# A change to a kernel

A Trainium2 kernel in Tile. Each change is traced through the code before it is run; then its result is given, and at the end why.

## The inputs

From the reference program:

~~~python
D_MODEL = 1024
BATCH = 1
SEQ = 2048
DEPTH = 1
DEC_BATCH = 8
DEC_SEQ = 8
PAST_LEN = 2048
PAGE_SIZE = 128
H_RET = D_MODEL // 256
DK_RET = 128
DV_RET = 128
H_SB = D_MODEL // 128
D_SB = 64
RET_W = H_RET * DV_RET
SB_W = H_SB * D_SB
MIX_W = RET_W + SB_W
IN_W = 4 * RET_W + 3 * SB_W
D_FF = ((8 * D_MODEL // 3 + 127) // 128) * 128
CONV_W = 3
BLOCK = 128
ROPE_BASE = 10000.0
EPS = 1e-6
N_ADA = 6
SB_BIAS_INIT = -8.0
kernel_name = "hymba_retention_stickbreaking_convffn_step"
_drawn_inputs = setup_inputs
def setup_inputs(seed: int = 0) -> dict:
    key = jax.random.key(seed)
    ks = jax.random.split(key, 24)
    f32 = jnp.float32
    n_pages = PAST_LEN // PAGE_SIZE
    n_used = DEC_BATCH * n_pages
    n_phys = n_used + max(1, n_used // 4)
    def nrm(k, shape, s):
        return jax.random.normal(k, shape, f32) * s
    page_table = jax.random.permutation(ks[4], n_phys)[:n_used].reshape(DEC_BATCH, n_pages).astype(jnp.int32)
    return {
        'x_prompt': nrm(ks[0], (BATCH, SEQ, D_MODEL), 1.0),
        'x_sample': nrm(ks[1], (DEC_BATCH, DEC_SEQ, D_MODEL), 1.0),
        'cache_k_pages': nrm(ks[2], (DEPTH, n_phys, PAGE_SIZE, H_SB, D_SB), 1.0),
        'cache_v_pages': nrm(ks[3], (DEPTH, n_phys, PAGE_SIZE, H_SB, D_SB), 1.0),
        'page_table': page_table,
        'state_ret': nrm(ks[5], (DEPTH, DEC_BATCH, H_RET, DK_RET, DV_RET), 0.5),
        'state_conv': nrm(ks[6], (DEPTH, DEC_BATCH, CONV_W - 1, D_FF), 1.0),
        'c_prompt': nrm(ks[7], (BATCH, D_MODEL), 1.0),
        'c_sample': nrm(ks[8], (DEC_BATCH, D_MODEL), 1.0),
        'w_ada': nrm(ks[9], (DEPTH, D_MODEL, N_ADA * D_MODEL), 0.5 * D_MODEL ** -0.5),
        'b_ada': nrm(ks[10], (DEPTH, N_ADA * D_MODEL), 0.02),
        'norm_mix': 1.0 + nrm(ks[11], (DEPTH, D_MODEL), 0.02),
        'w_in': nrm(ks[12], (DEPTH, D_MODEL, IN_W), D_MODEL ** -0.5),
        'ret_gn': 1.0 + nrm(ks[13], (DEPTH, RET_W), 0.02),
        'sb_gn': 1.0 + nrm(ks[14], (DEPTH, SB_W), 0.02),
        'sb_bias': SB_BIAS_INIT + nrm(ks[23], (DEPTH, H_SB), 0.1),
        'w_out': nrm(ks[15], (DEPTH, MIX_W, D_MODEL), MIX_W ** -0.5),
        'norm_ffn': 1.0 + nrm(ks[16], (DEPTH, D_MODEL), 0.02),
        'w_up_gate': nrm(ks[17], (DEPTH, D_MODEL, D_FF), D_MODEL ** -0.5),
        'w_up_val': nrm(ks[18], (DEPTH, D_MODEL, D_FF), D_MODEL ** -0.5),
        'conv_w': nrm(ks[19], (DEPTH, CONV_W, D_FF), CONV_W ** -0.5),
        'conv_b': nrm(ks[20], (DEPTH, D_FF), 0.02),
        'w_down': nrm(ks[21], (DEPTH, D_FF, D_MODEL), D_FF ** -0.5),
        'norm_final': 1.0 + nrm(ks[22], (D_MODEL,), 0.02),
    }
def setup_inputs(seed=0):
    import zlib
    import numpy as np
    out = dict(_drawn_inputs(seed))
    spreads = {}
    factors = {'ret_gn': 8.0,
     'sb_gn': 8.0,
     'sb_bias': 7.2,
     'norm_ffn': 2.92,
     'conv_b': 8.0,
     'norm_final': 2.819}
    for name, (base, spread) in spreads.items():
        noise = np.random.default_rng([zlib.crc32(name.encode()), seed]).standard_normal(out[name].shape)
        drawn = base * np.exp(spread * noise) if base else spread * noise
        out[name] = __import__('jax').numpy.asarray(drawn.astype(out[name].dtype))
    for name, factor in factors.items():
        out[name] = (out[name] * factor).astype(out[name].dtype)
    return out
~~~

## The kernel

This version passes the check below. Parts that the changes do not touch are left out, as marked.

~~~python
import numpy as np
import concourse.bass as bass
from concourse import mybir
F32 = mybir.dt.float32
F32R = mybir.dt.float32r
I32 = mybir.dt.int32
AF = mybir.ActivationFunctionType
ALU = mybir.AluOpType
PSUM = bass.MemoryType.PSUM
DRAM = bass.MemoryType.DRAM
P = 128
D = 1024
KT = D // P
SEQ = 2048
NB = 4
TB = SEQ // NB
NT = TB // P
DB = 8
DS = 8
NS = DB * DS
HR = 4
HS = 8
DH = 64
IN_W = 3584
DFF = 2816
FT = DFF // P
PAST = 2048
PAGE = 128
NPG = PAST // PAGE
NPHYS = 160
EPS = 1e-6
SCALE = 0.125
RQ, RK, RV, RG, SQ, SK, SV = 0, 512, 1024, 1536, 2048, 2560, 3072
PARTS = [(0, 6), (6, 12), (12, 18), (18, 22)]
def _consts():
# ... lines 36 to 38 left out
    pos = np.concatenate([np.arange(SEQ), np.tile(PAST + np.arange(DS), DB)]).astype(f4)
# ... lines 40 to 46 left out
    def decays(c):
        idx = np.arange(c)
        diff = (idx[None, :] - idx[:, None]).astype(np.float64)
        qd = np.exp((idx + 1)[None, :] * lg[:, None])
        kd = np.exp((c - 1 - idx)[None, :] * lg[:, None])
        pre = np.where(diff[None] >= 0, np.exp(-(idx + 1)[None, :, None] * lg[:, None, None]), 0.0)
        return pre * dks, qd, kd * dks, np.exp(c * lg)
    decp, qdp, kdp, cdp = decays(P)
    decs, qds, kds, cds = decays(DS)
    ident = np.eye(P)
    dect = decp.transpose(1, 0, 2).reshape(P, HR * P)
    qdec = qdp.T
    kdec = kdp.T
    tok = np.arange(NS)
    same = (tok[:, None] // DS) == (tok[None, :] // DS)
    decT = np.zeros((P, HR, NS))
    for h in range(HR):
        decT[:NS, h] = np.where(same, decs[h][tok[:, None] % DS, tok[None, :] % DS], 0.0)
    qdecs = np.zeros((P, HR))
    qdecs[:NS] = qds[:, tok % DS].T
    kdecs = np.zeros((P, HR))
    kdecs[:NS] = kds[:, tok % DS].T
    rowmask = np.zeros((P, DB))
    rowmask[:NS] = (tok[:, None] // DS) == np.arange(DB)[None, :]
    r = np.arange(P)
    rh, rq = (r % 64) // DS, r % DS
    hm8 = (rh[:, None] == np.arange(HS)[None, :]).astype(np.float64)
    m8 = (np.arange(DS)[None, :] < rq[:, None]).astype(np.float64)
    gsum = (rq[:, None] == np.arange(DS)[None, :]).astype(np.float64)
    selb = np.zeros((P, P))
    selb[:HS] = np.arange(HS)[:, None] == rh[None, :]
    bo2 = np.zeros((P, 2))
    bo2[:64, 0] = 1
    bo2[64:, 1] = 1
    sel4 = np.zeros((P, P))
    sel4[0, :64] = sel4[2, :64] = 1
    sel4[1, 64:] = sel4[3, 64:] = 1
    fold = np.zeros((P, 9))
    for i in range(9):
        fold[i, i] = fold[9 + i, i] = fold[18, i] = 1
    selp = np.zeros((P, P))
    selp[0] = selp[9] = selp[18] = 1
    sels = np.zeros((P, NS))
    for t in range(NS):
        sels[1 + t // DS, t] = sels[10 + t // DS, t] = sels[18, t] = 1
    parts = dict(
        ident=ident, selb=selb, bo2=bo2, sel4=sel4, fold=fold, selp=selp, sels=sels,
        hm8=hm8, m8=m8, gsum=gsum, kdec=kdec, kdecs=kdecs, qdec=qdec, qdecs=qdecs, rowmask=rowmask,
        dect=dect, decs=decT.reshape(P, HR * NS),
    )
    off, cols, where = 0, [], {}
    for n, a in parts.items():
        where[n] = (off, a.shape[1])
        cols.append(a)
        off += a.shape[1]
    return rot, np.ascontiguousarray(np.concatenate(cols, 1).astype(f4)), where, [
        [float(v) for v in c] for c in (cdp, cds)
    ]
ROT, CON, WHERE, CDS = _consts()
C_SMALL = WHERE["dect"][0]
class _Stream:
    def __init__(self, gen, total):
        self.gen, self.total, self.got, self.live = gen, float(total), 0.0, True
    def step(self):
        try:
            got = next(self.gen)
        except StopIteration:
            self.live = False
            return True
        if got is None:
            return False
        self.got += got
        return True
def _weave(streams, until=None):
    while any(s.live for s in streams) and (until is None or until.live):
        for s in sorted((s for s in streams if s.live), key=lambda s: s.got / s.total):
            if s.step():
                break
        else:
            raise RuntimeError("streams wait for each other")
def body(tc, I, O):
# ... lines 128 to 131 left out
    def T(pl, shape, dt, tag):
        count[0] += 1
        return pl.tile(shape, dt, tag=tag, name=f"{tag}_{count[0]}")
    def tt(eng, o, a, b, op):
        eng.tensor_tensor(o, a, b, op)
    def f(ap):
        return ap.bitcast(F32)
    def dma(eng, o, i):
        eng.dma_start(f(o) if o.dtype == F32R else o, f(i) if i.dtype == F32R else i)
    def ld(o, i):
        dma(sp, o, i)
    def sv(o, i):
        dma(sp, o, i)
    def split(hi, lo, src, eng=dve):
        act.copy(hi, src)
        tt(eng, lo, src, f(hi), ALU.subtract)
# ... lines 148 to 153 left out
    dram_cm = tc.tile_pool(name="dram", bufs=1, space=DRAM)
    dram = dram_cm.__enter__()
    q_sc = [[T(dram, [2, P, TB], F32, f"q{g}{j}") for j in range(4)] for g in range(NB)]
    k_sc = [[T(dram, [2, P, TB], F32, f"k{g}{j}") for j in range(4)] for g in range(NB)]
    v_sc = [T(dram, [NT, P, HS, 2 * DH], F32, f"v{g}") for g in range(NB)]
    qs_sc = T(dram, [4, 2, P, NS], F32, "qs")
    ks_sc = T(dram, [4, 2, P, NS], F32, "ks")
# ... lines 161 to 175 left out
    cp_cm = tc.tile_pool(name="con", bufs=1)
# ... lines 177 to 179 left out
    c9_cm = tc.tile_pool(name="c9", bufs=1, side="right")
# ... lines 181 to 183 left out
    ld(c9[1:9, :], I["c_sample"])
    con = T(cp, [P, C_SMALL], F32, "con")
    ld(con, I["con"][:, 0:C_SMALL])
    def cc(n, p=P):
        o, w = WHERE[n]
        return con[:p, o : o + w]
    def load_c(pl, n, p=P):
        o, w = WHERE[n]
        t = T(pl, [p, w], F32, "c_" + n)
        ld(t, I["con"][:p, o : o + w])
        return t
    ident = cc("ident")
    coef = [T(cp, [P, KT, 9], F32, f"coef{i}") for i in range(4)]
    vecs = T(cp, [P, 108], F32, "vecs")
# ... lines 198 to 201 left out
    TILES = [(i, i * P, P) for i in range(NT)]
    V_NM, V_NF, V_CW, V_CB, V_SG = 0, 8, 16, 82, 104
    sm_cm = tc.tile_pool(name="small", bufs=3)
    wraw_cm = tc.tile_pool(name="wraw", bufs=2)
    whl_cm = tc.tile_pool(name="whl", bufs=6)
    wraw, whl, small = wraw_cm.__enter__(), whl_cm.__enter__(), sm_cm.__enter__()
    act_cm = tc.tile_pool(name="act", bufs=1)
    actp = act_cm.__enter__()
    acts = [T(actp, [P, 4, 2, TB + NS], F32R, f"act{i}") for i in range(2)]
    def psum_pools(nd, nz, na):
        cms = [
            tc.tile_pool(name="psd", bufs=nd, space=PSUM, reuse_waits="tile"),
            tc.tile_pool(name="psz", bufs=nz, space=PSUM, reuse_waits="tile"),
        ]
        if na:
            cms.append(tc.tile_pool(name="psa", bufs=na, space=PSUM))
        return cms, [c.__enter__() for c in cms]
    ps_cms, (psd, psz, psa) = psum_pools(4, 3, 1)
    def pd():
        return T(psd, [P, 512], F32, "d")
    def pz():
        return T(psz, [P, 512], F32, "z")
    def w_split(src, a, b, eng=dve):
        hi = T(whl, [P, a * b], F32R, "whl").rearrange("p (a b) -> p a b", a=a)
        lo = T(whl, [P, a * b], F32R, "whl").rearrange("p (a b) -> p a b", a=a)
        split(hi, lo, src, eng)
        return hi, lo
    def w_fm(src, c0):
        raw = T(wraw, [P, 2048], F32, "raw").rearrange("p (a b) -> p a b", a=8)
        ld(raw, src[:, c0 : c0 + 256].rearrange("(k p) c -> p k c", p=P))
        for m in range(2):
            yield w_split(raw[:, :, m * P : (m + 1) * P], 8, P)
    def w_rows(src, r0, n, c0, pl=None):
        for r in range(r0, r0 + n, 4):
            m = min(4, r0 + n - r)
            raw = T(pl or wraw, [P, 2048], F32, "raw").rearrange("p (a b) -> p a b", a=4)
            ld(
                raw[:, :m],
                src[r * P : (r + m) * P, c0 : c0 + 512].rearrange("(k p) c -> p k c", p=P),
            )
            yield r - r0, raw[:, :m]
    def w_tm(src, r0, n, c0):
        for r, raw in w_rows(src, r0, n, c0):
            for q in range(0, raw.shape[1], 2):
                yield r + q, w_split(raw[:, q : q + 2], 2, 512)
    def mm3(ps, s, m, start, stop):
        (sh, sl), (mh, ml) = s, m
        pe.matmul(ps, sh, mh, start=start, stop=False)
        pe.matmul(ps, sh, ml, start=False, stop=False)
        pe.matmul(ps, sl, mh, start=False, stop=stop)
    def tok_mm(ps, x, w, start, stop):
        if isinstance(x, tuple):
            mm3(ps, x, w, start, stop)
        else:
            pe.matmul(ps, x, w[0], start=start, stop=False)
            pe.matmul(ps, x, w[1], start=False, stop=stop)
    def fold(ps, n, pl):
        if n == P:
            return ps
        s = T(pl, [P, 512], F32, "hf")[:n]
        act.copy(s, ps[n : 2 * n])
        tt(dve, s, ps[:n], s, ALU.add)
        return s
    def side_by_side(x):
        return x.rearrange("p c n -> p (c n)")
    def act_rows(k, tile, smp):
        i, o, n = tile
        if i == NT:
            return side_by_side(smp[:, k])
        return acts[k // 4][:, k % 4, 0, o : o + n], acts[k // 4][:, k % 4, 1, o : o + n]
    def chunks(t):
        return [(0, 512)] if t == 512 else [(0, 288), (288, 576)]
    def fm_banks(t):
        return [(pd() if c0 == 0 else pz(), c0, c1) for c0, c1 in chunks(t)]
    def fm_chunk(wt, acts, ps, c0, c1, ks=range(KT)):
        for k in ks:
            a = acts[k // 4][:, k % 4]
            mm3(ps, (wt[0][:, k, :], wt[1][:, k, :]), (a[:, 0, c0:c1], a[:, 1, c0:c1]), k == 0, k == KT - 1)
    def dense_fm(wt, acts, t):
        out = fm_banks(t)
        for k in range(KT):
            a = acts[k // 4][:, k % 4]
            for ps, c0, c1 in out:
                mm3(
                    ps[:, : c1 - c0], (wt[0][:, k, :], wt[1][:, k, :]), (a[:, 0, c0:c1], a[:, 1, c0:c1]),
                    k == 0, k == KT - 1,
                )
        return out
    def by_tile(tiles, k0, n):
        order = [(k, tile) for k in range(k0, k0 + 2) for tile in tiles]
        return sorted(order, key=lambda kt: kt[1]) if k0 == n - 2 else order
# ... lines 293 to 305 left out
    def fm_tiles(src, c0, acts, t, wts):
        if wts:
            yield from enumerate(dense_pair(wts, acts, t, t != 512))
        else:
            for m, wt in enumerate(w_fm(src, c0)):
                yield m, dense_fm(wt, acts, t)
    def rstd_of(ss, n, scale, p=P):
        t = T(small, [P, 8], F32, "rs_a")
        r = T(small, [P, 8], F32, "rs_b")
        pool.tensor_scalar(t[:p, :n], ss, scale, EPS, ALU.mult, ALU.add)
        tt(pool, r[:p, :n], t[:p, :n], nhalf[:p, :n], ALU.pow)
        return r
    def row_rstd(x, junks, p=P):
        ss = T(small, [P, 2], F32, "ss")
        for c, junk in enumerate(junks):
            act.activation(junk[:p, :512], x[:p, c * 512 : (c + 1) * 512], AF.Square, accum_out=ss[:p, c : c + 1])
        return rows_rstd(ss, p)
    def rows_rstd(ss, p=P):
        t = T(small, [P, 1], F32, "sst")
        tt(pool, t[:p], ss[:p, 0:1], ss[:p, 1:2], ALU.add)
        return rstd_of(t[:p], 1, 1.0 / D, p)
    def row_norm(x, out, junk, p=P):
        r = row_rstd(x, [junk[:, :512], junk[:, 512:]], p)
        act.activation(out[:p, :], x[:p, :], AF.Copy, scale=r[:p, 0:1])
    def half_features(x, o, n, kh, A, B, acts, hpool):
        ks = slice(kh * 4, kh * 4 + 4)
        ps = pz()
        for k in range(4):
            pe.transpose(
                ps[:, k * n : (k + 1) * n], x[:n, k * P : (k + 1) * P], ident[:n, :n]
            )
        h = T(hpool, [P, 512], F32, "hf")
        if n == P and kh == 0:
            v = lambda a: a[:, : 4 * n].rearrange("p (k t) -> p k t", k=4)
            cf = lambda a: a[:, ks, 0:1].to_broadcast([P, 4, n])
            tt(dve, v(h), v(ps), cf(A), ALU.mult)
            tt(dve, v(h), v(h), cf(B), ALU.add)
        elif n == P:
            for k in range(4):
                c = slice(k * P, (k + 1) * P)
                act.activation(
                    h[:, c], ps[:, c], AF.Identity, bias=B[:, 4 + k, 0:1], scale=A[:, 4 + k, 0:1]
                )
        else:
            for k in range(4):
                v = lambda a: a[:, k * n : (k + 1) * n].rearrange("p (b t) -> p b t", b=DB)
                cf = lambda a: a[:, kh * 4 + k, 1:9].unsqueeze(2).to_broadcast([P, DB, DS])
                tt(dve, v(h), v(ps), cf(A), ALU.mult)
                tt(dve, v(h), v(h), cf(B), ALU.add)
        hi, lo = acts[:, :, 0, o : o + n], acts[:, :, 1, o : o + n]
        src = h[:, : 4 * n].rearrange("p (k t) -> p k t", k=4)
        act.copy(hi, src)
        tt(pool if n == P and kh else dve, lo, src, f(hi), ALU.subtract)
    def to_features(xs, o, n, A, B, acts, hpool):
        for kh in range(2):
            half_features(xs[kh], o, n, kh, A, B, acts[kh], hpool)
    def sb_norm(o, n, pl, gain, tag):
        w = min(P, n)
        nt = n // w
        sq = T(pl, [P, n], F32, "sbsq")
        act.activation(sq, o, AF.Square)
        yield
        pm = pz()
        for t in range(nt):
            pe.matmul(pm[:w, 2 * t : 2 * t + 2], sq[:, t * w : (t + 1) * w], cc("bo2"), start=True, stop=True)
        ms = T(small, [P, 8], F32, "sbms")
        dve.tensor_copy(ms[:w, : 2 * nt], pm[:w, : 2 * nt])
        r = rstd_of(ms[:w, : 2 * nt], 2 * nt, 1.0 / DH, w)
        r4 = T(small, [P, 4, 4], F32, "sbr4")
        rh = T(small, [P, 8], F32R, "sbrh")
        rv = r[:w, : 2 * nt].rearrange("p (t a) -> p t a", a=2)
        rhv = rh[:w, : 2 * nt].rearrange("p (t a) -> p t a", a=2)
        pool.tensor_copy(rhv, rv)
        pool.tensor_copy(r4[:w, :nt, 0:2], f(rhv))
        tt(pool, r4[:w, :nt, 2:4], rv, f(rhv), ALU.subtract)
        yield
        pt = pz()
        for t in range(nt):
            pe.transpose(pt[:4, t * w : (t + 1) * w], r4[:w, t, :], ident[:w, :w])
        rt = T(pl, [P, n], F32R, "sbsq")[:4]
        act.copy(rt, pt[:4, :n])
        yield
        pb = pz()
        pe.matmul(pb[:, :n], sel4, rt, start=True, stop=True)
        out = T(pl, [P, n], F32, tag)
        dve.scalar_tensor_tensor(out, o, gain, pb[:, :n], ALU.mult, ALU.mult)
        return out
    def prep(pl, kp):
        sg = T(pl, [P, D], F32, "hj")[:9]
        act.activation(sg, c9, AF.Sigmoid)
        tt(dve, c9, c9, sg, ALU.mult)
        ps = pz()
        for k in range(KT):
            pe.transpose(ps[:, k * 16 : k * 16 + 9], c9[:, k * P : (k + 1) * P], ident[:9, :9])
        s18 = T(kp, [P, KT, 18], F32R, "s18")
        split(s18[:, :, 0:9], s18[:, :, 9:18], ps[:, : KT * 16].rearrange("p (k s) -> p k s", s=16)[:, :, 0:9])
        return s18
    def vectors(pl):
        rows = T(pl, [108, P], F32, "vrows")
        for nme, o, n in (
            ("norm_mix", V_NM, 8), ("norm_ffn", V_NF, 8), ("conv_w", V_CW, 66),
            ("conv_b", V_CB, 22), ("sb_gn", V_SG, 4),
        ):
            src = I[nme][0]
# ... lines 410 to 414 left out
        ps = pz()
        pe.transpose(ps[:, :108], rows, ident[:108, :108])
        dve.tensor_copy(vecs, ps[:, :108])
    def state_rows(pl):
        ps = pz()
        for half in range(2):
            r = T(pl, [P, 2048], F32, "raw")[:16, : DFF // 2]
            ld(r, I["state_conv"][0].rearrange("b j d -> (b j) d")[:, half * (DFF // 2) : (half + 1) * (DFF // 2)])
            for q in range(FT // 2):
                i = half * (FT // 2) + q
                pe.transpose(ps[:, i * 16 : (i + 1) * 16], r[:, q * P : (q + 1) * P], ident[:16, :16])
        dve.tensor_copy(
            scarry, ps[:, : FT * 16].rearrange("p (i b j) -> p i b j", i=FT, b=DB)
        )
    def ada(pl, s18, js, first=None):
        for j in js:
            ar = T(pl, [P, 512], F32, "ar")[:19]
            if first is not None:
                ps = pd()
                for k0, raw in first.pop(j, None) or w_rows(I["w_ada"][0], 0, KT, j * 512, pl):
                    for q in range(0, 4, 2):
                        w = w_split(raw[:, q : q + 2], 2, 512)
# ... lines 437 to 463 left out
            if kind in (2, 5):
                i = kind // 3
                for sel, dst, n in (("selp", gp_sc[i], P), ("sels", gs_sc[i], NS)):
                    p2 = pz()
                    pe.matmul(p2[:n, :], cc(sel, 19), ar, start=True, stop=True)
                    s = T(pl, [P, 512], F32, "hf")
                    dve.tensor_copy(s[:n, :], p2[:n, :])
                    sv(dst[:, half * 512 : (half + 1) * 512], s[:n, :])
# ... lines 472 to 489 left out
            yield 0.9
    def raw_features(hp, xT):
        for i, o, n in TILES + [(NT, TB, NS)]:
            x = T(hp, [P, D], F32, "hx")
# ... lines 494 to 519 left out
    def in_rows(g, ip, i):
        x = T(ip, [P, D], F32, "vst" if i == 2 else "xt")
        ld(x, xp[g * TB + i * P : g * TB + (i + 1) * P, :])
        r = row_rstd(x, [T(ip, [P, 512], F32, "hf") for _ in range(2)])
        act.activation(x, x, AF.Copy, scale=r[:, 0:1])
        return x[:, :512], x[:, 512:]
    def in_block(g, ip, smp):
        samp = g == 0
        t = TB + (NS if samp else 0)
        rt = T(ip, [P, 2, t], F32, "rot")
# ... lines 530 to 537 left out
        def put(dst, dst_s, st):
            sv(dst.rearrange("c p t -> p c t"), st[:, :, :TB])
            if samp:
                sv(dst_s.rearrange("c p t -> p c t"), st[:, :, TB:])
# ... lines 542 to 574 left out
        def token_major(col, fin, then=None):
# ... lines 576 to 585 left out
            for i, o, n in tiles:
                fin(i, n, fold(pss[i], n, ip))
        def fin_v(i, n, ps):
            s = T(ip, [P, 512], F32, "hf")
            act.copy(s[:n], ps[:n])
            h = T(ip, [P, 2, 512], F32R, "vst")
            if i < NT:
                sv(O["v_rows_prompt"][g * TB + i * P : g * TB + (i + 1) * P, :], s)
                hv = h.rearrange("p c d -> p (c d)").rearrange("p (h c d) -> p h c d", h=HS, c=2)
                s3 = s.rearrange("p (h d) -> p h d", h=HS)
                split(hv[:, :, 0, :], hv[:, :, 1, :], s3)
                sv(v_sc[g][i], hv.rearrange("p h c d -> p h (c d)"))
# ... lines 598 to 601 left out
        def fin_rv(i, n, ps):
            s = T(ip, [P, 512], F32, "hf")
            act.copy(s[:n], ps[:n])
            sv(rv_sc[g][i] if i < NT else rvs_sc, s[:n])
        def fin_rg(i, n, ps):
            s = T(ip, [P, 512], F32, "hf")
            act.activation(s[:n], ps[:n], AF.Sigmoid)
            tt(dve, s[:n], ps[:n], s[:n], ALU.mult)
            tt(pool, s[:n], s[:n], gnm[0][:n], ALU.mult)
            sv(rg_sc[g][i] if i < NT else rgs_sc, s[:n])
        def ret_qk():
            for j2 in range(2):
                for col, sc, ss in ((RQ, rq_sc, rqs_sc), (RK, rk_sc, rks_sc)):
                    for m, outs in fm_tiles(w_in, col + j2 * 256, acts, t, first_in.pop((g, j2, col), None)):
                        h = 2 * j2 + m
                        o = T(ip, [P, t], F32, "kf")
                        for ps, c0, c1 in outs:
# ... lines 619 to 621 left out
                            act.copy(sw[64:128, :n], ps[0:64, :n])
                            tt(dve, o[:, c0:c1], ps[:, :n], rt[:, 0, c0:c1], ALU.mult)
                            tt(pool, sw[:, :n], sw[:, :n], rt[:, 1, c0:c1], ALU.mult)
                            tt(dve, o[:, c0:c1], o[:, c0:c1], sw[:, :n], ALU.add)
                        sv(sc[g][h], o[:, :TB])
# ... lines 627 to 629 left out
        def next_weights():
            col = RQ if g + 1 == NB - 1 else SQ
            first_in[g + 1, 0, col] = list(w_fm(w_in, col))
        def look_ahead():
            if g + 1 < NB:
                for i in range(3):
                    ahead[(g + 1, i)] = in_rows(g + 1, ip, i)
        def stick():
            yield from sb_qk()
            if g == NB - 1:
                look_ahead()
            yield from token_major(SV, fin_v)
            done.add(("in", g))
        def retn():
            yield from ret_qk()
            yield from token_major(RV, fin_rv)
            if g < NB - 1:
                look_ahead()
            yield from token_major(RG, fin_rg, next_weights if g < NB - 1 else None)
            done.add(("ret", g))
        if g == NB - 1:
            yield from retn()
            yield from stick()
        else:
            yield from stick()
            yield from retn()
    def decode(dp):
        pt32 = T(dp, [1, DB * NPG], I32, "ptab")
        ld(pt32, I["page_table"].rearrange("(o b) n -> o (b n)", o=1))
        sbc = T(dp, [HS, 1], F32, "sbc")
        ld(sbc, I["sb_bias"].rearrange("o h -> h o"))
        ps = pz()
        pe.matmul(ps[:, 0:1], cc("selb", HS), sbc, start=True, stop=True)
        bias = T(dp, [P, 2], F32, "dbias")
        dve.tensor_scalar(bias[:, 0:1], ps[:, 0:1], 1.0, None, ALU.mult)
        dve.tensor_scalar(bias[:, 1:2], ps[:, 0:1], -1.0, None, ALU.mult)
        m8 = cc("m8")
        m8n = T(dp, [P, DS], F32, "m8n")
        dve.tensor_scalar(m8n, m8, -1.0, 1.0, ALU.mult, ALU.add)
        while ("in", 0) not in done:
            yield None
        yield 69.0
        qsm = T(dp, [P, 4, 2, NS], F32R, "qsm")
        ksm = T(dp, [P, 4, 2, NS], F32R, "ksm")
        for j in range(4):
            ld(qsm[:, j], qs_sc[j].rearrange("c p t -> p c t"))
            ld(ksm[:, j], ks_sc[j].rearrange("c p t -> p c t"))
        oT = T(dp, [P, 4, NS], F32, "oT")
        loads = []
        def page(src, b, n, tag):
            i = b * NPG + n
            if len(loads) < 8:
                r = sp.value_load(pt32[0:1, i : i + 1], min_val=0, max_val=NPHYS - 1)
            else:
                with tc.issue_after(loads[-8].ins):
                    r = sp.value_load(pt32[0:1, i : i + 1], min_val=0, max_val=NPHYS - 1)
            t = T(dp, [P, 512], F32, tag)
            loads.append(sp.dma_start(t, src[bass.ds(r, 1)].rearrange("a p d -> (a p) d")))
            return t
        qbd, z2, aT, aTn, khls, cys, vhs, accs = {}, {}, {}, {}, {}, {}, {}, {}
        def k_load(pr, sg, bi):
            b = 2 * pr + bi
            if sg == 7:
                q = T(dp, [P, 672], F32R, "qbd")
                pool.memset(f(q), 0.0)
                for a in range(2):
# ... lines 696 to 702 left out
                qbd[b] = q
            khl = khls[bi] = T(dp, [P, 2, 4, 264], F32R, "khl")
            if sg == 7:
                for c in range(2):
                    pool.tensor_copy(khl[:, c, :, 256:264], f(ksm[:, :, c, b * DS : (b + 1) * DS]))
            for p in range(2):
                kr = page(pages_k, b, 2 * sg + p, "page")
                ps = pz()
                for j in range(4):
                    pe.transpose(ps[:, j * P : (j + 1) * P], kr[:, j * P : (j + 1) * P], ident)
                pv = ps.rearrange("p (j t) -> p j t", j=4)
                split(khl[:, 0, :, p * P : (p + 1) * P], khl[:, 1, :, p * P : (p + 1) * P], pv)
        def k_z(pr, sg, bi):
# ... lines 716 to 718 left out
            if bi == 0:
                z2[sg] = T(dp, [P, 264], F32, "z2")
            zp = pz()
            for j in range(4):
                for c in range(2):
# ... lines 724 to 726 left out
                    )
            zl = T(dp, [64, 264], F32, "zl")
            act.copy(zl[:, :n], zp[64:128, :n])
            tt(dve, z2[sg][bi * 64 : bi * 64 + 64, :n], zp[0:64, :n], zl[:, :n], ALU.add)
            if bi == 0:
                return
            z = z2.pop(sg)
            be = T(dp, [P, 264], F32, "dbe")
            om = T(dp, [P, 272], F32, "dom")
            act.activation(be[:, :n], z[:, :n], AF.Sigmoid, bias=bias[:, 0:1], scale=SCALE)
            act.activation(om[:, :n], z[:, :n], AF.Sigmoid, bias=bias[:, 1:2], scale=-SCALE)
            if first:
                tt(pool, be[:, 256:264], be[:, 256:264], m8, ALU.mult)
                tt(dve, om[:, 256:264], om[:, 256:264], m8n, ALU.max)
                pool.memset(om[:, n : n + 1], 1.0)
                init = 1.0
# ... lines 743 to 746 left out
            dve.tensor_tensor_scan(rv, rv, rv, init, ALU.mult, ALU.bypass)
            cys[pr] = T(dp, [P, 1], F32, "dcy")
            pool.tensor_copy(cys[pr], om[:, 0:1])
            tt(dve, be[:, :n], be[:, :n], om[:, 1 : n + 1], ALU.mult)
            aT[pr, sg] = be
        def k_at(pr, sg):
            be = aT[pr, sg]
            t = aT[pr, sg] = T(dp, [P, 2, 2, P], F32R, "aT")
            ps = pz()
            for p in range(2):
                pe.transpose(ps[:, p * P : (p + 1) * P], be[:, p * P : (p + 1) * P], ident)
            pv = ps[:, :256].rearrange("p (g b r) -> p g b r", g=2, b=2)
            split(t[:, :, :, 0:64], t[:, :, :, 64:128], pv)
            if sg == 7:
                n = aTn[pr] = T(dp, [DS, 2, P], F32R, "aTn")
                ps = pz()
                pe.transpose(ps[:DS, :P], be[:, 256:264], ident)
                pv = ps[:DS, :P].rearrange("p (b r) -> p b r", b=2)
                split(n[:, :, 0:64], n[:, :, 64:128], pv)
        def v_load(pr, bi, n):
            b = 2 * pr + bi
            vh = vhs[pr, bi, n] = T(dp, [P, 2, 512], F32R, "vhl")
            if n == NPG:
                ld(vh[:DS], vs_sc[:, b * DS : (b + 1) * DS, :].rearrange("c p d -> p c d"))
            else:
                split(vh[:, 0], vh[:, 1], page(pages_v, b, n, "page"))
        def v_mm(pr, bi, n):
            b, vh = 2 * pr + bi, vhs.pop((pr, bi, n))
            if n == NPG:
                accs[b] = T(psa, [P, 512], F32, "acc")
                st, k = aTn[pr][:, bi, :], DS
            else:
                st, k = aT[pr, n // 2][:, n % 2, bi, :], P
            for c in range(2):
                pe.matmul(accs[b], st, vh[:k, c, :], start=(n == NPG and c == 0), stop=(n == 0 and c == 1))
            if n == 0:
                tm = vhs[b] = T(dp, [P, 512], F32, "tm")
                heads = lambda x: x.rearrange("p (h d) -> p h d", h=HS)
                tt(dve, heads(tm), heads(accs[b]), cc("hm8").unsqueeze(2).to_broadcast([P, HS, DH]), ALU.mult)
        def v_out(b):
            tm = vhs.pop(b)
            ps = pz()
            for j in range(4):
                pe.matmul(ps[:, j * DS : (j + 1) * DS], tm[:, j * P : (j + 1) * P], cc("gsum"), start=True, stop=True)
            dve.tensor_copy(oT[:, :, b * DS : (b + 1) * DS], ps[:, : 4 * DS].rearrange("p (j t) -> p j t", j=4))
        ks = [(pr, sg, bi) for pr in range(DB // 2) for sg in range(7, -1, -1) for bi in range(2)]
        vs = [(pr, bi, n) for pr in range(DB // 2) for bi in range(2) for n in range(NPG, -1, -1)]
        ready, nv = 0, 0
        def v_step():
            if nv >= 2 and vs[nv - 2][2] == 0:
                v_out(2 * vs[nv - 2][0] + vs[nv - 2][1])
            if 1 <= nv <= len(vs):
                v_mm(*vs[nv - 1])
            if nv < len(vs):
                v_load(*vs[nv])
        for t in range(len(ks) + 4):
            if t >= 4 and t % 2 == 1 or t == len(ks) + 3:
                u = (t - 4) // 2
                if u < len(ks) // 2:
                    k_at(*ks[2 * u][:2])
                    if u % 8 == 7:
                        ready = u // 8 + 1
            if 1 <= t <= len(ks):
                k_z(*ks[t - 1])
            if t < len(ks):
# ... lines 812 to 822 left out
        for j in range(4):
            m = yield from steps(sb_norm(oT[:, j, :], NS, dp, vecs[:, V_SG + j : V_SG + j + 1], "dm"), 0.2)
            mh = T(dp, [P, 2, NS], F32R, "dmh")
            split(mh[:, 0], mh[:, 1], m)
            sv(mixs_sc[4 + j], mh)
        done.add("decode")
    def group_norm(ps, gg, qd, pl, n):
        mv = T(pl, [P, HR, 2], F32, "mv")
        for h in range(HR):
            st = T(pl, [P, 6], F32, "bst")
            dve.bn_stats(st[:n], ps[:n, h * P : (h + 1) * P])
            dve.bn_aggr(mv[:n, h, :], st[:n])
        va = T(pl, [P, HR], F32, "va")
        tt(pool, va[:n], mv[:n, :, 1], qd, ALU.mult)
        tt(pool, va[:n], va[:n], qd, ALU.mult)
        r = rstd_of(va[:n], HR, 1.0, n)
        tt(pool, r[:n, :HR], r[:n, :HR], qd, ALU.mult)
        nm = T(pl, [P, HR], F32, "nm")
        tt(pool, nm[:n], mv[:n, :, 0], r[:n, :HR], ALU.mult)
        pool.tensor_scalar(nm[:n], nm[:n], -1.0, None, ALU.mult)
        on = T(pl, [P, 512], F32, "on")
        for h in range(HR):
            act.activation(
# ... lines 846 to 849 left out
        return on
    def ret_out(on, n, pl, dst):
        pt = pz()
        for h in range(HR):
            pe.transpose(pt[:, h * n : (h + 1) * n], on[:n, h * P : (h + 1) * P], ident[:n, :n])
        pv = pt[:, : HR * n].rearrange("p (h t) -> p h t", h=HR)
        for h2 in range(0, HR, 2):
            mh = T(pl, [P, 2, 2, n], F32R, "rmh")
            split(mh[:, :, 0, :], mh[:, :, 1, :], pv[:, h2 : h2 + 2])
            for h in range(2):
                sv(dst(h2 + h), mh[:, h])
    def retention(rp):
        dect = load_c(rp, "dect")
        S = [None]
        st = {}
# ... lines 865 to 910 left out
        def third(c):
            g, i = divmod(c, NT)
            ret_out(st.pop(c), P, rp, lambda h: mix_sc[g][h][:, :, i * P : (i + 1) * P])
            if i == NT - 1:
                done.add(("rdone", g))
# ... lines 916 to 929 left out
    def retention_sample(rp):
        decs = load_c(rp, "decs", NS)
# ... lines 932 to 938 left out
        for h in range(HR):
# ... lines 940 to 944 left out
            S = [T(rp, [P, 4, P], F32, "rmh") for _ in range(2)]
# ... lines 946 to 954 left out
            dve.tensor_scalar(km, ps[:NS, :P], cc("kdecs", NS)[:, h : h + 1], None, ALU.mult)
# ... lines 956 to 963 left out
            for half in range(2):
                vm = T(rp, [NS, 4, P], F32, "scd")
                tt(
                    dve, vm, v[:NS, hs].unsqueeze(1).to_broadcast([NS, 4, P]),
                    cc("rowmask", NS)[:, half * 4 : half * 4 + 4].unsqueeze(2).to_broadcast([NS, 4, P]),
                    ALU.mult,
                )
                ps = pz()
                pe.matmul(ps, km, vm.rearrange("p b v -> p (b v)"), start=True, stop=True)
                sh = S[half].rearrange("p b v -> p (b v)")
                dve.scalar_tensor_tensor(sh, sh, CDS[1][h], ps, ALU.mult, ALU.add)
                sv(O["ret_state_sample"][half * 4 : half * 4 + 4, h].rearrange("b k v -> k b v"), S[half])
            yield 4.0
        ret_out(group_norm(po, gg, cc("qdecs", NS), rp, NS), NS, rp, lambda h: mixs_sc[h])
        yield 1.0
    def attention(blocks, tp):
        units = [(g, j, a, s) for g in blocks for j in range(4) for a in range(2) for s in range(g, -1, -1)]
        qs, kv, As, hl, accs, cys, o2s, posts = {}, {}, {}, {}, {}, {}, {}, []
        def qk(u, i):
            g, j, a, s = units[u]
            h, diag, ds = 2 * j + a, s == g, slice(a * DH, (a + 1) * DH)
            if i == 0:
                if diag:
                    qs[g, h] = T(tp, [P, 512], F32R, "aq")
                    for c in range(2):
                        ld(qs[g, h][c * 64 : c * 64 + 64], q_sc[g][j][c, ds, :])
                kk = T(tp, [P, 2, 512], F32R, "akk")
                for c in range(2):
                    ld(kk[c * 64 : c * 64 + 64], k_sc[s][j][:, ds, :].rearrange("c p t -> p c t"))
                vv = T(tp, [P, NT, P], F32R, "avv")
                ld(vv, v_sc[s][:, :, h, :].rearrange("i p d -> p i d"))
                kv[u] = kk, vv
# ... lines 996 to 998 left out
            for c in range(2):
                pe.matmul(z[:, :n], qs[g, h][:, i * P : (i + 1) * P], kk[:, c, :n], start=c == 0, stop=c == 1)
            be = T(tp, [P, 512], F32, "abe")
            om = T(tp, [P, 520], F32, "aom")
            act.activation(om[:, :n], z[:, :n], AF.Sigmoid, bias=nb[:, h : h + 1], scale=-SCALE)
            act.activation(be[:, :n], z[:, :n], AF.Sigmoid, bias=bb[:, h : h + 1], scale=SCALE)
# ... lines 1005 to 1017 left out
            if s > 0:
                cys[i] = T(tp, [P, 1], F32, f"acy{i}")
                pool.tensor_copy(cys[i], om[:, 0:1])
            tt(dve, be[:, :n], be[:, :n], om[:, 1 : n + 1], ALU.mult)
            As[u, i] = be
        def turn(u, kt):
            g, j, a, s = units[u]
            i0 = kt if s == g else 0
            ps = pz()
            for i in range(i0, NT):
                pe.transpose(ps[:, i * P : (i + 1) * P], As[u, i][:, kt * P : (kt + 1) * P], ident)
            cs = slice(i0 * P, 512)
            ah, al = T(tp, [P, 512], F32R, "ahl"), T(tp, [P, 512], F32R, "ahl")
            split(ah[:, cs], al[:, cs], ps[:, cs])
            hl[u, kt] = ah, al
        def av(u, kt):
            g, j, a, s = units[u]
            cs = slice(kt * P if s == g else 0, 512)
            if s == g and kt == 0:
                accs[0] = T(psa, [P, 512], F32, "acc")
            for c, m in enumerate(hl.pop((u, kt))):
                pe.matmul(
                    accs[0][:, cs], kv[u][1][:, kt, :], m[:, cs],
                    start=(s == g and kt == 0 and c == 0), stop=(s == 0 and kt == NT - 1 and c == 1),
                )
            if s == 0 and kt == NT - 1:
                if a == 0:
                    o2s[0] = T(tp, [P, 512], F32, "o2")
                lo = T(tp, [P, 512], F32, "sbsq")[:64]
                act.copy(lo, accs[0][64:128, :])
                tt(dve, o2s[0][a * DH : (a + 1) * DH, :], accs[0][0:64, :], lo, ALU.add)
                if a == 1:
                    posts.append(post(g, j, o2s[0]))
        def post(g, j, o2):
            m = yield from sb_norm(o2, 512, tp, vecs[:, V_SG + j : V_SG + j + 1], "sbsq")
            mh = [T(tp, [P, 512], F32R, "ahl") for _ in range(2)]
            split(mh[0], mh[1], m)
            for c in range(2):
                sv(mix_sc[g][4 + j][:, c, :], mh[c])
            if j == 3:
                done.add(("attn", g))
        total = 4 * len(units)
        t = 0
        while t < total + 6 or posts:
            if 5 <= t < total + 5:
                turn(*divmod(t - 5, 4))
            if 6 <= t < total + 6:
                av(*divmod(t - 6, 4))
            if t < total:
                while ("in", units[t // 4][0]) not in done:
                    yield None
                qk(*divmod(t, 4))
            if posts:
                try:
                    next(posts[0])
                except StopIteration:
# ... lines 1074 to 1122 left out
    def load_g(i, half, fp, spool):
        cs = slice(half * 512, half * 512 + 512)
        gm = T(fp, [P, 512], F32, "gp")
        ld(gm, gp_sc[i][:, cs])
        gs = None
        if spool:
            gs = T(spool, [P, 512], F32, "gs")[:NS]
            ld(gs, gs_sc[i][:, cs])
        return gm, gs
    def residual(ps, gate, x2, half, n, fp, eng):
        cs = slice(half * 512, half * 512 + 512)
        tmp = T(fp, [P, 512], F32, "hf")
        tt(dve, tmp[:n], fold(ps, n, fp)[:n], gate[:n, :], ALU.mult)
        tt(eng, x2[:n, cs], x2[:n, cs], tmp[:n], ALU.add)
    def ffn_block(g, x2, fp, samp, after=None):
# ... lines 1138 to 1170 left out
        for f0, f1 in PARTS:
# ... lines 1172 to 1200 left out
            def one(pss, tile, fi, w, q):
                i, o, n = tile
                x, xs = ffs[fi]
                tok_mm(
                    pss[i], side_by_side(xs) if i == NT else (x[:, 0, o : o + n], x[:, 1, o : o + n]),
                    (w[0][:, q, :], w[1][:, q, :]), fi == f0, fi == f1 - 1,
                )
            if samp and last:
                conv_state(FT - 2, fp)
            def finish(i, o, n, nf, eng):
                y = T(fp, [P, 2 * t], F32, "ff")
                act.activation(y[:n, :512], x2[i][:n, 512:], AF.Square, accum_out=ss[i][:n, 1:2])
                tt(eng, y[:n, 512:D], x2[i][:n, 512:], nf[:n], ALU.mult)
                yield
                r = rows_rstd(ss[i], n)
                act.activation(y[:n, :512], x2[i][:n, :512], AF.Copy, scale=r[:n, 0:1])
                dve.tensor_scalar(y[:n, 512:D], y[:n, 512:D], r[:n, 0:1], None, ALU.mult)
                sv(O["y_prompt"][g * TB + o : g * TB + o + n, :] if i < NT else O["y_sample"], y[:n, :D])
            for half in range(2):
                if last and half and after is not None:
                    got = yield from after
                if last:
                    nf = T(fp, [P, 512], F32, "gp")
# ... lines 1224 to 1255 left out
    def conv_state(fi, fp):
        s = T(fp, [P, 512], F32, "hf")
        ps = pz()
        for q in range(2):
            cs = T(fp, [P, 18], F32, "cvc")
            pool.tensor_copy(cs[:, 0:2], carry[:, fi + q, :])
            pool.tensor_copy(cs[:, 2:18], scarry[:, fi + q].rearrange("p b j -> p (b j)"))
            pe.transpose(ps[:18, q * P : (q + 1) * P], cs, ident)
        act.copy(s[:18, : 2 * P], ps[:18, : 2 * P])
        cs = slice(fi * P, (fi + 2) * P)
        sv(O["conv_state_prompt"][:, cs], s[0:2, : 2 * P])
        sv(O["conv_state_sample"].rearrange("b j d -> (b j) d")[:, cs], s[2:18, : 2 * P])
    def steps(gen, cost):
        while True:
            try:
                next(gen)
            except StopIteration as e:
                return e.value
            yield cost
    def chain(*gens):
        for g in gens:
            yield from g
    tile_pool = lambda name, bufs=1: tc.tile_pool(name=name, bufs=bufs, reuse_waits="tile")
    with tile_pool("in1", 2) as ip0:
        ip = _Bufs(ip0, dict(xt=2, rot=1, hf=3, st=2, kf=2, vst=1, ar=1, s18=1, gnm=1))
        with tile_pool("head", 2) as hp0:
            hp = _Bufs(hp0, dict(hx=3, hj=1, xT=1, vrows=1, raw=4, ar=2))
            first = {2: list(w_rows(I["w_ada"][0], 0, KT, 1024, hp))}
            s18 = prep(hp, ip)
            xT = T(hp, [P, KT, TB + NS], F32, "xT")
            feats = raw_features(hp, xT)
            vectors(hp)
            for n, _ in enumerate(ada(hp, s18, (2, 0, 3), first)):
                if n:
                    next(feats, None)
            for _ in ada(hp, s18, (1,), first):
                pass
            first_in[0, 0, SQ] = list(w_fm(w_in, SQ))
            modulate(xT, coef[0], coef[1], acts, range(4))
            modulate(xT, coef[0], coef[1], acts, range(4, 8))
            bb = T(cp, [P, HS], F32, "bb")
            ld(bb, I["sb_bias"][0].partition_broadcast(P))
            nb = T(cp, [P, HS], F32, "nb")
            dve.tensor_scalar(nb, bb, -1.0, None, ALU.mult)
            sel4 = T(cp, [4, P], F32R, "sel4")
            dve.tensor_copy(sel4, cc("sel4", 4))
            gnm.append(T(ip, [P, 512], F32, "gnm"))
            ld(gnm[0], I["ret_gn"][0].partition_broadcast(P))
            state_rows(hp)
        c9_cm.__exit__(None, None, None)
        with tile_pool("dec", 2) as dp0:
            dp = _Bufs(
                dp0,
                dict(smp=1, page=3, khl=2, vhl=3, aT=10, qsm=1, ksm=1, oT=1,
                     tm=1, sbsq=1, dm=1, dmh=1, ptab=1, sbc=1, dbias=1, m8n=1),
            )
            smp = T(dp, [P, KT, 2, NS], F32R, "smp")
            for kh in range(2):
                pool.tensor_copy(smp[:, kh * 4 : kh * 4 + 4], f(acts[kh][:, :, :, TB:]))
            ins = _Stream(
                chain(*[in_block(g, ip, smp) for g in range(NB)]), 650.0
            )
            rest = _Stream(ada(ip, s18, (4, 5, 6, 7, 8, 9, 10, 11)), 60.0)
            side = _Stream(decode(dp), 490.0)
            _weave([ins, side, rest], side)
        with tile_pool("ret", 1) as rp0, tile_pool("att0", 2) as tp0:
            rp = _Bufs(rp0, dict(rmh=3, qT=2, kT=1, rv=2, rg=2, scd=2, km=1, on=3, S=2, bst=4, mv=2, nm=2, va=2))
            tp = _Bufs(tp0, dict(aq=1, abe=6, aom=2, ahl=4, o2=1, sbsq=1))
            ins.total, ins.got = 650.0 - ins.got, 0.0
            _weave([
                ins,
                rest,
                _Stream(chain(retention_sample(rp), retention(rp)), 100.0),
                _Stream(attention([0], tp), 60),
            ])
    right = lambda name, bufs=1: tc.tile_pool(name=name, bufs=bufs, side="right", reuse_waits="tile")
    att_cm, x3_cm = right("att", 2), right("x3")
    tp = _Bufs(att_cm.__enter__(), dict(abe=8, aom=2, ahl=6, o2=1, sbsq=1))
    with tile_pool("mlp") as fp0:
        fp = _Bufs(fp0, dict(ff=12, hf=3, a=2, c=3, gp=4))
        side_pool = []
        def last_pool():
            att_cm.__exit__(None, None, None)
            side_pool.append(_Bufs(x3_cm.__enter__(), dict(ff=5, gs=2, smp=1, a=2, c=4, hf=4)))
            return side_pool[0]
        state = []
        def mlps():
            st = yield from out_block(0, lambda: fp, fp, False)
            for g in range(3):
                nxt = out_block(g + 1, last_pool if g == 2 else lambda: fp, fp, g == 2)
                st = yield from ffn_block(g, st, fp, False, nxt)
            state.append(st)
        _weave([_Stream(mlps(), 1230.0), _Stream(attention([1, 2, 3], tp), 420)])
    with tile_pool("mlp3") as fp0:
        fp = _Two(side_pool[0], ("a", "c", "hf"), _Bufs(fp0, dict(ff=9, gp=4, gs=2, cvc=4)))
        for _ in ffn_block(3, state[0], fp, True):
            pass
    for c in (x3_cm, *reversed(ps_cms)):
# ... lines 1354 to 1356 left out
class _Bufs:
    def __init__(self, pool, bufs):
        self.pool, self.bufs = pool, bufs
    def tile(self, shape, dt, tag, name):
        if tag in self.bufs:
            return self.pool.tile(shape, dt, tag=tag, name=name, bufs=self.bufs[tag])
        return self.pool.tile(shape, dt, tag=tag, name=name)
class _Two:
    def __init__(self, first, tags, second):
        self.first, self.tags, self.second = first, tags, second
    def tile(self, shape, dt, tag, name):
        return (self.first if tag in self.tags else self.second).tile(shape, dt, tag=tag, name=name)
_INS = [
# ... lines 1370 to 1373 left out
_OUTS = [
    ("y_prompt", (SEQ, D), (1, SEQ, D)),
    ("y_sample", (NS, D), (DB, DS, D)),
    ("k_rows_prompt", (SEQ, 512), (1, 1, SEQ, HS, DH)),
    ("v_rows_prompt", (SEQ, 512), (1, 1, SEQ, HS, DH)),
    ("k_rows_sample", (NS, 512), (1, DB, DS, HS, DH)),
    ("v_rows_sample", (NS, 512), (1, DB, DS, HS, DH)),
    ("ret_state_prompt", (HR, P, P), (1, 1, HR, P, P)),
    ("ret_state_sample", (DB, HR, P, P), (1, DB, HR, P, P)),
# ... lines 1383 to 1385 left out
def kernel(**inputs):
    import concourse.bacc as _bacc
    import concourse.tile as _tile
    from concourse.bass_utils import run_bass_kernel_spmd as _run
    nc = _bacc.Bacc("TRN2", target_bir_lowering=False, num_devices=1)
    arrays, ins, outs = {}, {}, {}
# ... lines 1392 to 1394 left out
    for key, a in arrays.items():
        ins[key[3:]] = nc.dram_tensor(key, a.shape, mybir.dt.from_np(a.dtype), kind="ExternalInput").ap()
    for name, shape, _ in _OUTS:
        outs[name] = nc.dram_tensor(f"out_{name}", shape, F32, kind="ExternalOutput").ap()
    with _tile.TileContext(nc) as tc:
        body(tc, ins, outs)
    r = _run(nc, [arrays], core_ids=[0])
    return tuple(r.results[0][f"out_{name}"].reshape(shape) for name, _, shape in _OUTS)
~~~

## The check

Each version is built for the chip and then run in the instruction-level simulator with its race detector on. The run must end, and the outputs must be finite and agree with the reference within bounds. A version can fail by a data race, a semaphore race, a deadlock, NaN or inf, wrong values, a read of memory that it has not written, or a refusal by the build. The simulator fills memory that was never written with NaN and refuses most reads of bytes that still belong to an earlier tile. Tile gives a tile its slot at its first write; tiles of one tag take their slots in the order in which the code first writes them, while other ready work may be reordered; a deadlock over slots is found when the kernel is built. The race detector takes semaphore waits and drains, with what follows from them, as order. Queue order serves between TensorE's matmuls and transposes, except in the row-tile case below; on another engine it does not order a compute instruction's write after an earlier compute instruction's read, whatever the distance. It also counts as data races, when nothing orders them, two engines on one PSUM bank and 32-partition quadrant, reads included; two matmuls from different row tiles of one tiling mode into one bank and quadrant; and two Pool instructions in which different Q7 cores both read or both write the same 16 partitions, the cores being counted from each operand's start partition. A wait on an engine's compute instruction covers its earlier compute instructions. Most reads of SBUF or PSUM bytes last written under another tensor's name are refused, padding included.

## Change 1, to the kernel above

~~~diff
--- before.py
+++ after.py
@@ -90,9 +90,9 @@
     for t in range(NS):
         sels[1 + t // DS, t] = sels[10 + t // DS, t] = sels[18, t] = 1
     parts = dict(
-        ident=ident, selb=selb, bo2=bo2, sel4=sel4, fold=fold, selp=selp, sels=sels,
-        hm8=hm8, m8=m8, gsum=gsum, kdec=kdec, kdecs=kdecs, qdec=qdec, qdecs=qdecs, rowmask=rowmask,
-        dect=dect, decs=decT.reshape(P, HR * NS),
+        ident=ident, bo2=bo2, fold=fold, selp=selp, sels=sels,
+        kdec=kdec, kdecs=kdecs, qdec=qdec, qdecs=qdecs, rowmask=rowmask,
+        hm8=hm8, m8=m8, gsum=gsum, selb=selb, sel4=sel4, dect=dect, decs=decT.reshape(P, HR * NS),
     )
     off, cols, where = 0, [], {}
     for n, a in parts.items():
@@ -103,7 +103,7 @@
         [float(v) for v in c] for c in (cdp, cds)
     ]
 ROT, CON, WHERE, CDS = _consts()
-C_SMALL = WHERE["dect"][0]
+C_SMALL = WHERE["hm8"][0]
 class _Stream:
     def __init__(self, gen, total):
         self.gen, self.total, self.got, self.live = gen, float(total), 0.0, True
@@ -359,7 +359,7 @@
     def to_features(xs, o, n, A, B, acts, hpool):
         for kh in range(2):
             half_features(xs[kh], o, n, kh, A, B, acts[kh], hpool)
-    def sb_norm(o, n, pl, gain, tag):
+    def sb_norm(o, n, pl, gain, tag, wait=0, rtag="sbrt"):
         w = min(P, n)
         nt = n // w
         sq = T(pl, [P, n], F32, "sbsq")
@@ -378,11 +378,12 @@
         pool.tensor_copy(rhv, rv)
         pool.tensor_copy(r4[:w, :nt, 0:2], f(rhv))
         tt(pool, r4[:w, :nt, 2:4], rv, f(rhv), ALU.subtract)
-        yield
+        for _ in range(1 + wait):
+            yield
         pt = pz()
         for t in range(nt):
             pe.transpose(pt[:4, t * w : (t + 1) * w], r4[:w, t, :], ident[:w, :w])
-        rt = T(pl, [P, n], F32R, "sbsq")[:4]
+        rt = T(pl, [P, n], F32R, rtag)[:4]
         act.copy(rt, pt[:4, :n])
         yield
         pb = pz()
@@ -659,11 +660,11 @@
         sbc = T(dp, [HS, 1], F32, "sbc")
         ld(sbc, I["sb_bias"].rearrange("o h -> h o"))
         ps = pz()
-        pe.matmul(ps[:, 0:1], cc("selb", HS), sbc, start=True, stop=True)
+        selb, hm8, m8, gsum = [load_c(dp, n, p) for n, p in (("selb", HS), ("hm8", P), ("m8", P), ("gsum", P))]
+        pe.matmul(ps[:, 0:1], selb, sbc, start=True, stop=True)
         bias = T(dp, [P, 2], F32, "dbias")
         dve.tensor_scalar(bias[:, 0:1], ps[:, 0:1], 1.0, None, ALU.mult)
         dve.tensor_scalar(bias[:, 1:2], ps[:, 0:1], -1.0, None, ALU.mult)
-        m8 = cc("m8")
         m8n = T(dp, [P, DS], F32, "m8n")
         dve.tensor_scalar(m8n, m8, -1.0, 1.0, ALU.mult, ALU.add)
         while ("in", 0) not in done:
@@ -782,12 +783,12 @@
             if n == 0:
                 tm = vhs[b] = T(dp, [P, 512], F32, "tm")
                 heads = lambda x: x.rearrange("p (h d) -> p h d", h=HS)
-                tt(dve, heads(tm), heads(accs[b]), cc("hm8").unsqueeze(2).to_broadcast([P, HS, DH]), ALU.mult)
+                tt(dve, heads(tm), heads(accs[b]), hm8.unsqueeze(2).to_broadcast([P, HS, DH]), ALU.mult)
         def v_out(b):
             tm = vhs.pop(b)
             ps = pz()
             for j in range(4):
-                pe.matmul(ps[:, j * DS : (j + 1) * DS], tm[:, j * P : (j + 1) * P], cc("gsum"), start=True, stop=True)
+                pe.matmul(ps[:, j * DS : (j + 1) * DS], tm[:, j * P : (j + 1) * P], gsum, start=True, stop=True)
             dve.tensor_copy(oT[:, :, b * DS : (b + 1) * DS], ps[:, : 4 * DS].rearrange("p (j t) -> p j t", j=4))
         ks = [(pr, sg, bi) for pr in range(DB // 2) for sg in range(7, -1, -1) for bi in range(2)]
         vs = [(pr, bi, n) for pr in range(DB // 2) for bi in range(2) for n in range(NPG, -1, -1)]
@@ -1049,7 +1050,7 @@
                 if a == 1:
                     posts.append(post(g, j, o2s[0]))
         def post(g, j, o2):
-            m = yield from sb_norm(o2, 512, tp, vecs[:, V_SG + j : V_SG + j + 1], "sbsq")
+            m = yield from sb_norm(o2, 512, tp, vecs[:, V_SG + j : V_SG + j + 1], "sbsq", 1, "ahl" if g else "sbrt")
             mh = [T(tp, [P, 512], F32R, "ahl") for _ in range(2)]
             split(mh[0], mh[1], m)
             for c in range(2):
@@ -1298,7 +1299,7 @@
             nb = T(cp, [P, HS], F32, "nb")
             dve.tensor_scalar(nb, bb, -1.0, None, ALU.mult)
             sel4 = T(cp, [4, P], F32R, "sel4")
-            dve.tensor_copy(sel4, cc("sel4", 4))
+            dve.tensor_copy(sel4, load_c(hp, "sel4", 4))
             gnm.append(T(ip, [P, 512], F32, "gnm"))
             ld(gnm[0], I["ret_gn"][0].partition_broadcast(P))
             state_rows(hp)
@@ -1307,7 +1308,7 @@
             dp = _Bufs(
                 dp0,
                 dict(smp=1, page=3, khl=2, vhl=3, aT=10, qsm=1, ksm=1, oT=1,
-                     tm=1, sbsq=1, dm=1, dmh=1, ptab=1, sbc=1, dbias=1, m8n=1),
+                     tm=1, sbsq=1, sbrt=1, dm=1, dmh=1, ptab=1, sbc=1, dbias=1, m8n=1),
             )
             smp = T(dp, [P, KT, 2, NS], F32R, "smp")
             for kh in range(2):
@@ -1320,7 +1321,7 @@
             _weave([ins, side, rest], side)
         with tile_pool("ret", 1) as rp0, tile_pool("att0", 2) as tp0:
             rp = _Bufs(rp0, dict(rmh=3, qT=2, kT=1, rv=2, rg=2, scd=2, km=1, on=3, S=2, bst=4, mv=2, nm=2, va=2))
-            tp = _Bufs(tp0, dict(aq=1, abe=6, aom=2, ahl=4, o2=1, sbsq=1))
+            tp = _Bufs(tp0, dict(aq=1, abe=6, aom=2, ahl=4, o2=1, sbsq=1, sbrt=1))
             ins.total, ins.got = 650.0 - ins.got, 0.0
             _weave([
                 ins,
~~~

### Trace

1. The hunks in order.
 - `parts`: column order changes; hm8, m8, gsum, selb and sel4 move behind rowmask, ahead of dect.
 - `C_SMALL`: now `WHERE["hm8"][0]`, so `con` is narrower.
 - `sb_norm`: new arguments `wait` and `rtag`.
 - `sb_norm`: the second pause becomes `1 + wait` yields; `rt` leaves tag `sbsq` for `rtag`.
 - `decode`: selb, hm8, m8 and gsum come from `load_c(dp, ...)`.
 - `v_mm`, `v_out`: use those tiles.
 - `post`: passes wait 1 and `"ahl" if g else "sbrt"`.
 - head: sel4 comes from `load_c(hp, "sel4", 4)`.
 - pool dictionaries of dec and att0: `sbrt=1`.

2. Constant offsets. New order: ident 0..128, bo2 to 130, fold to 139, selp to 267, sels to 331, kdec, kdecs, qdec and qdecs to 347, rowmask to 355. So `C_SMALL` = 355. Before it was 635, and the difference of 280 columns is 128 + 128 + 24. The printed `cc` calls still made are ident, bo2, selp, sels, kdecs, qdecs and rowmask, all below 355. The five moved names have no printed `cc` left. Cuts inside ada, retention and group_norm are hidden; `sels` with 19 rows fits.

3. Do the new loads supply the bytes that are read? `load_c` makes a [p, w] tile, and `ld` writes all of it from `I["con"][:p, o : o + w]`, which still has every column. selb is [8, 128] against sbc [8, 1]: contraction 8 on both sides, output 128 rows. hm8, m8 and gsum are [128, 8], as before. sel4 is [4, 128] F32, copied by VectorE into the F32R `sel4`, which is what `pe.matmul(pb[:, :n], sel4, rt, ...)` reads. Every byte has a writer under its own name, and Tile places the waits on the DMAs.

4. Space. `con` shrinks by 280 × 4 = 1120 bytes. In dec the additions are two slots of 512 bytes for c_selb, six small slots and 256 bytes for sbrt. In att0, sbrt adds 2048 bytes, net +928. In head, c_sel4 takes 1024. Growth is small and the full totals cannot be formed.

5. Decode's call of `sb_norm`: wait is 0, rtag is "sbrt", n = 64. sq takes sbsq, rt takes sbrt, out takes "dm". `steps` drives it to the end one j at a time. Each single slot has its last reader written before its next writer: sq is read by the bo2 matmuls, rt by the pb matmul. This use holds.

6. `post` in attention. Counting yields: one after `act.activation(sq, o, AF.Square)`, two after r4, one after `act.copy(rt, ...)`. That makes four yields, so the fifth `next` runs the pb matmul, `dve.scalar_tensor_tensor(out, o, gain, ...)`, and the split. Before the change there were three yields and the fourth `next` finished. The driver calls `next(posts[0])` once per t, after `turn`, `av` and `qk`. A post appended in `av` at t0 therefore gets its first `next` in t0 and its fifth in t0+4, where it was t0+3.

7. Question: does anything in `av` at t0+4 share the post's single slots? For attention([0], tp), `range(g, -1, -1)` gives s = 0 only, so units are (0,0,0,0), (0,0,1,0), (0,1,0,0) and so on, four trips each. `av(u, 3)` runs at t = 6 + 4u + 3. Unit 1 (j=0, a=1) ends at t0 = 13 and appends the post. Unit 2 (j=1, a=0) ends at t = 17 = t0+4.
 - t=13: first `next`, sq written (sbsq) from o2(j=0).
 - t=14: pm, ms, r4; sq's last reader.
 - t=15: the added bare pause.
 - t=16: pt transposes, rt written in sbrt.
 - t=17: `av(2, 3)` first, then `qk(4, 1)`, then the fifth `next`.

8. What `av(2, 3)` writes at t=17. As a == 0, `o2s[0] = T(tp, [P, 512], F32, "o2")` makes a new o2 tile; the att0 dictionary gives `o2=1`. Then `lo = T(tp, [P, 512], F32, "sbsq")[:64]` and `act.copy(lo, accs[0][64:128, :])` take the single sbsq slot, free since t=14. Then `tt(dve, o2s[0][0:64, :], accs[0][0:64, :], lo, ALU.add)` is the first write of the new o2, and lo's only reader.

9. Can the new o2 get its slot? The old o2 is still read by `scalar_tensor_tensor(out, o, gain, pb...)`, written later in the same trip. So the add waits for that instruction. By itself a reordering could place the post's instruction first, since the two have no data link. But its output is `out = T(pl, [P, n], F32, tag)` with tag "sbsq", `sbsq=1`. The order of first writes in that tag is sq, lo, out. So out waits for lo's release, lo's release waits for the add, the add waits for the old o2's release, and that waits for the instruction writing out. The cycle is closed with no way round it.

10. Was it closed before? At t=16 the fourth `next` wrote out, and the split read it; both stood before lo of t=17. The order in sbsq was sq, rt, out, lo, and the old o2's last reader preceded the new o2's writer. The added yield is what moves it across. Moving rt out of sbsq frees only rt, not out or o2.

11. Could hidden lines alter the count? The lines after `except StopIteration:` are cut, but they run only when a post has ended. The `while ("in", ...)` pause does not advance t. Nothing in the printed loop steps a post twice in one trip.

12. Blocks 1 to 3: for g = 1 a half takes 8 trips, so the next a = 0 end is at t0+8, after the post finishes at t0+4. lo at t0+4 does not occur there. With six ahl slots, rt is written at t0+3 and read at t0+4, with one turn's pair of ahl tiles and then the post's own pair behind it. No reuse falls before its read.

13. Weighing. Constants, loads and operands close. In attention([0]) the first post's finish falls behind the next head's lo and o2 writes, and the single slots of sbsq and o2 wait on each other. This follows from code order alone, on every schedule, and is expected when the kernel is built. The forecast is a deadlock over slots.

Verdict before the run: it deadlocks (chance of passing: 4 in 100).

### Result

The version deadlocked.

~~~text
DeadlockException: Deadlock detected!
Tile aq_2409_13044 (needed by I-13045, InstDMACopy from kernel.py::140) is waiting for a slot of tag 'aq' of pool 'att0' (bufs=1); all of that tag's slots are held by aq_2309_12644.
Tile akk_2510_13484 (needed by I-13485, InstDMACopy from kernel.py::140) is waiting for a slot of tag 'akk' of pool 'att0' (bufs=2); all of that tag's slots are held by akk_2310_12647, akk_2410_13047.
Tile acc_2359_12836 (needed by I-12837, InstMatmult from kernel.py::1040) is waiting for a slot of tag 'acc' of pool 'psa' (bufs=1); all of that tag's slots are held by acc_2257_12432.
Tile avv_2411_13050 (needed by I-13051, InstDMACopy from kernel.py::140) is waiting for a slot of tag 'avv' of pool 'att0' (bufs=2); all of that tag's slots are held by avv_2207_12216, avv_2311_12650.
Tile o2_2339_12778 (needed by I-12781, InstTensorTensor from kernel.py::136) is waiting for a slot of tag 'o2' of pool 'att0' (bufs=1); all of that tag's slots are held by o2_2139_11930.
Tile sbsq_2345_12798 (needed by I-12799, InstTensorScalarPtr from kernel.py::392) is waiting for a slot of tag 'sbsq' of pool 'att0' (bufs=1); all of that tag's slots are held by sbsq_2340_12779.
Tile kT_2445_13220 (needed by I-13221, InstDMACopy from kernel.py::140) is waiting for a slot of tag 'kT' of pool 'ret' (bufs=1); all of that tag's slots are held by kT_2399_13016.
Tile qT_2498_13451 (needed by I-13452, InstDMACopy from kernel.py::140) is waiting for a slot of tag 'qT' of pool 'ret' (bufs=2); all of that tag's slots are held by qT_2398_13014, qT_2444_13218.
Tile rv_2500_13455 (needed by I-13456, InstDMACopy from kernel.py::140) is waiting for a slot of tag 'rv' of pool 'ret' (bufs=2); all of that tag's slots are held by rv_2400_13018, rv_2446_13222.
Tile z_2384_12954 (needed by I-12955, InstMatmult from kernel.py::1001) is waiting for a slot of tag 'z' of pool 'psz' (bufs=3); all of that tag's slots are held by z_2344_12796, z_2356_12828, z_2381_12945.
[cut]
~~~

## Trying a fix

Step 9 found this cycle: I-12799, the write of out (`sbsq_2345`), needs lo's slot (`sbsq_2340_12779`), while lo's reader I-12781, writing `o2_2339`, needs `o2_2139_11930`, which I-12799 reads. The repair finishes block 0's post before `lo`; only its added pause is at fault.

~~~diff
--- before.py
+++ after.py
@@ -1051,5 +1051,7 @@
                     posts.append(post(g, j, o2s[0]))
         def post(g, j, o2):
-            m = yield from sb_norm(o2, 512, tp, vecs[:, V_SG + j : V_SG + j + 1], "sbsq", 1, "ahl" if g else "sbrt")
+            m = yield from sb_norm(
+                o2, 512, tp, vecs[:, V_SG + j : V_SG + j + 1], "sbsq", 1 if g else 0, "ahl" if g else "sbrt"
+            )
             mh = [T(tp, [P, 512], F32R, "ahl") for _ in range(2)]
             split(mh[0], mh[1], m)
~~~

With wait 0 in block 0 the post ends at t0+3, before the next `lo` and `o2` at t0+4. Blocks 1 to 3 keep the pause, since their next head ends at t0+8 or later, and six `ahl` slots cover `rt`. No slot or byte is added. What remains is a fault behind the deadlock, in hidden `cc` calls or in pools built later; the printed lines show none, so a pass is likely. Chance of passing: 90 in 100.

The patched version passed the check.

The run confirms that without the pause in block 0 the kernel builds and passes; the patched version was not run on a chip. The patch cures the fault for the check and adds no order. It gives up the added pause in `attention([0], tp)` alone; `sbrt`, the moved constants and blocks 1 to 3 keep the change. The run tested these together, so it proves none of them alone. No other printed call needs mending.

## Why change 1 failed

Tiles of one tag get their slots in the order in which the code first writes them. With one `sbsq` slot, `out` must wait until `lo` is released, so the instruction that writes `out` cannot be moved ahead to free the old `o2`, for which `lo`'s reader waits. The rule comes from the stated behaviour of Tile. Before the change, the post's last trip came one trip before the next head's `lo` and `o2`, so `out` already stood ahead of them. That one trip was the whole margin.

On a chip. The build stops while the instructions are being ordered, so no program exists and nothing reaches a chip.

The trace in hindsight. The forecast was right, by the real cause. Steps 7 to 9 decided it. Recounted and standing: 635 less 355 gives 280 columns, the post makes four yields, and units 1 and 2 end at 13 and 17.

Step 11 rested on left-out lines: that those after `except StopIteration:` "run only when a post has ended" follows from their place only as far as the handler reaches, and the result fits it. Step 12 holds, and the patched version, which keeps wait 1 and `ahl` for blocks 1 to 3, bears it out. The failing build stopped before the moved constants of steps 2 to 4 could be run; the patched version keeps them and passes.

To carry over. When a yield is added to a generator that shares tags with the loop driving it, recount, the shortest block first, which trip writes each tile, and check whether the loop's next tiles of those tags now come before the generator's last write and read. That new order is a deadlock only where the slots of those tags run out and the waits for them close a cycle.
